# Reordering start-up loads, the norm-1 gain path, and the last head's overlap with the output projection

A Trainium2 kernel in raw Bass, reviewed for correctness before it was run.

## The reference

~~~python
import math
import jax, jax.numpy as jnp
from jax import lax
import numpy as np
D_MODEL = 1024
BATCH = 1
SEQ = 1024
DEPTH = 1
MIX_WIDTH = D_MODEL
ATTN_WIDTH = MIX_WIDTH // 2
POOL_WIDTH = MIX_WIDTH - ATTN_WIDTH
N_DIFF_HEADS = 4
DIFF_HEAD_DIM = ATTN_WIDTH // N_DIFF_HEADS // 2
DIFF_V_DIM = 2 * DIFF_HEAD_DIM
POOL_WINDOWS = (2, 4, 8, 16)
N_POOL_GROUPS = len(POOL_WINDOWS)
POOL_GROUP_DIM = POOL_WIDTH // N_POOL_GROUPS
IN_WIDTH = 3 * ATTN_WIDTH + POOL_WIDTH
FF_MULTIPLE = 256
D_FF = ((8 * D_MODEL + 3 * FF_MULTIPLE - 1) // (3 * FF_MULTIPLE)) * FF_MULTIPLE
Q_BLOCK = 128
NORM_EPS = 1e-5
kernel_name = "hymba_diffattn_multiscale_pool_block"
def rms_norm(x, g):
    xf = x.astype(jnp.float32)
    y = xf * lax.rsqrt(jnp.mean(xf * xf, axis=-1, keepdims=True) + NORM_EPS)
    return (y * g.astype(jnp.float32)).astype(x.dtype)
def lambda_init(layer):
    return 0.8 - 0.6 * math.exp(-0.3 * layer)
def diff_attention(q, k, v, lam):
    seq = q.shape[1]
    scale = DIFF_HEAD_DIM ** -0.5
    q1 = jnp.transpose(q[:, :, :, 0, :], (0, 2, 1, 3)) * scale
    q2 = jnp.transpose(q[:, :, :, 1, :], (0, 2, 1, 3)) * scale
    k1 = jnp.transpose(k[:, :, :, 0, :], (0, 2, 1, 3))
    k2 = jnp.transpose(k[:, :, :, 1, :], (0, 2, 1, 3))
    vh = jnp.transpose(v, (0, 2, 1, 3)).astype(jnp.float32)
    outs = []
    for blk in range(seq // Q_BLOCK):
        start = blk * Q_BLOCK
        end = start + Q_BLOCK
        mask = jnp.arange(end)[None, :] <= (start + jnp.arange(Q_BLOCK))[:, None]
        s1 = jnp.einsum('bhqd,bhkd->bhqk', q1[:, :, start:end], k1[:, :, :end]).astype(jnp.float32)
        s2 = jnp.einsum('bhqd,bhkd->bhqk', q2[:, :, start:end], k2[:, :, :end]).astype(jnp.float32)
        s1 = jnp.where(mask, s1, -jnp.inf)
        s2 = jnp.where(mask, s2, -jnp.inf)
        attn = jax.nn.softmax(s1, axis=-1) - lam * jax.nn.softmax(s2, axis=-1)
        outs.append(jnp.einsum('bhqk,bhkv->bhqv', attn, vh[:, :, :end]))
    o = jnp.concatenate(outs, axis=2)
    return jnp.transpose(o, (0, 2, 1, 3)).astype(v.dtype)
def causal_multiscale_pool(u, pool_w, pool_scale):
    seq = u.shape[1]
    pos_count = (jnp.arange(seq) + 1)[None, :, None]
    ys = []
    for g, w in enumerate(POOL_WINDOWS):
        ug = u[..., g * POOL_GROUP_DIM:(g + 1) * POOL_GROUP_DIM].astype(jnp.float32)
        cs = jnp.cumsum(ug, axis=1)
        prev = jnp.pad(cs, ((0, 0), (w, 0), (0, 0)))[:, :seq]
        count = jnp.minimum(pos_count, w).astype(jnp.float32)
        resid = (cs - prev) / count - ug
        ys.append(jnp.einsum('bsc,cd->bsd', resid, pool_w[g].astype(jnp.float32)))
    y = jnp.concatenate(ys, axis=-1) * pool_scale.astype(jnp.float32)
    return y.astype(u.dtype)
def setup_inputs(seed: int = 0) -> dict:
    key = jax.random.key(seed)
    ks = jax.random.split(key, 14)
    f32 = jnp.float32
    def nrm(k, shape, fan_in):
        return jax.random.normal(k, shape, f32) * (fan_in ** -0.5)
    def gain(k, shape):
        return 1.0 + 0.02 * jax.random.normal(k, shape, f32)
    return {
        "x": jax.random.normal(ks[0], (BATCH, SEQ, D_MODEL), f32),
        "norm1_g": gain(ks[1], (DEPTH, D_MODEL)),
        "w_in": nrm(ks[2], (DEPTH, D_MODEL, IN_WIDTH), D_MODEL),
        "lam_qk": 0.1 * jax.random.normal(ks[3], (DEPTH, 4, DIFF_HEAD_DIM), f32),
        "subln_g": gain(ks[4], (DEPTH, DIFF_V_DIM)),
        "pool_w": nrm(ks[5], (DEPTH, N_POOL_GROUPS, POOL_GROUP_DIM, POOL_GROUP_DIM), POOL_GROUP_DIM),
        "pool_scale": gain(ks[6], (DEPTH, POOL_WIDTH)),
        "w_out": nrm(ks[7], (DEPTH, MIX_WIDTH, D_MODEL), MIX_WIDTH),
        "norm2_g": gain(ks[8], (DEPTH, D_MODEL)),
        "w_gate": nrm(ks[9], (DEPTH, D_MODEL, D_FF), D_MODEL),
        "w_up": nrm(ks[10], (DEPTH, D_MODEL, D_FF), D_MODEL),
        "w_down": nrm(ks[11], (DEPTH, D_FF, D_MODEL), D_FF),
        "final_g": gain(ks[12], (D_MODEL,)),
    }
def reference(x, norm1_g, w_in, lam_qk, subln_g, pool_w, pool_scale, w_out,
              norm2_g, w_gate, w_up, w_down, final_g):
    bsz, seq, _ = x.shape
    for layer in range(DEPTH):
        lam0 = lambda_init(layer)
        h = rms_norm(x, norm1_g[layer])
        proj = jnp.einsum('bsd,de->bse', h, w_in[layer])
        q = proj[..., :ATTN_WIDTH].reshape(bsz, seq, N_DIFF_HEADS, 2, DIFF_HEAD_DIM)
        k = proj[..., ATTN_WIDTH:2 * ATTN_WIDTH].reshape(bsz, seq, N_DIFF_HEADS, 2, DIFF_HEAD_DIM)
        v = proj[..., 2 * ATTN_WIDTH:3 * ATTN_WIDTH].reshape(bsz, seq, N_DIFF_HEADS, DIFF_V_DIM)
        u = proj[..., 3 * ATTN_WIDTH:]
        lq = lam_qk[layer].astype(jnp.float32)
        lam = (jnp.exp(jnp.sum(lq[0] * lq[1])) - jnp.exp(jnp.sum(lq[2] * lq[3])) + lam0)
        a = diff_attention(q, k, v, lam)
        a = (rms_norm(a, subln_g[layer]) * (1.0 - lam0)).reshape(bsz, seq, ATTN_WIDTH)
        p = causal_multiscale_pool(u, pool_w[layer], pool_scale[layer])
        mixed = jnp.concatenate([a, p], axis=-1)
        x = x + jnp.einsum('bse,ed->bsd', mixed, w_out[layer])
        h2 = rms_norm(x, norm2_g[layer])
        gate = jnp.einsum('bsd,df->bsf', h2, w_gate[layer])
        up = jnp.einsum('bsd,df->bsf', h2, w_up[layer])
        x = x + jnp.einsum('bsf,fd->bsd', jax.nn.silu(gate) * up, w_down[layer])
    return rms_norm(x, final_g)
_drawn_inputs = setup_inputs
def setup_inputs(seed=0):
    import zlib
    import numpy as np
    out = dict(_drawn_inputs(seed))
    spreads = {}
    factors = {'lam_qk': 8.0, 'subln_g': 5.884, 'pool_scale': 5.288, 'norm2_g': 5.004, 'final_g': 2.894}
    for name, (base, spread) in spreads.items():
        noise = np.random.default_rng([zlib.crc32(name.encode()), seed]).standard_normal(out[name].shape)
        drawn = base * np.exp(spread * noise) if base else spread * noise
        out[name] = __import__('jax').numpy.asarray(drawn.astype(out[name].dtype))
    for name, factor in factors.items():
        out[name] = (out[name] * factor).astype(out[name].dtype)
    return out
~~~

## The kernel before

This version passed the check below.

Parts that the change does not touch are left out, as marked.

~~~python
import math
from contextlib import ExitStack
import concourse.bass as bass
from concourse import mybir
F32 = mybir.dt.float32
F32R = mybir.dt.float32r
ALU = mybir.AluOpType
ACT = mybir.ActivationFunctionType
ENG = mybir.EngineType
P = 128
BANK = 512
POOL_WINDOWS = (2, 4, 8, 16)
NORM_EPS = 1e-5
LAMBDA_INIT = 0.8 - 0.6 * math.exp(-0.3 * 0)
MASKED = -1.0e30
LOWEST = -3.0e38
DMA_SCRATCH = 1024
KIB = 1024
def hybrid_block(nc, x, norm1_g, w_in, lam_qk, subln_g, pool_w, pool_scale, w_out,
                 norm2_g, w_gate, w_up, w_down, final_g, out):
    _, SEQ, D = x.shape
    HD = lam_qk.shape[2]
    VD = subln_g.shape[1]
    POOL = pool_scale.shape[1]
    G = POOL // P
    ATTN = D - POOL
    H = ATTN // VD
    FF = w_gate.shape[2]
    NT = SEQ // P
    KD = D // P
    NF = FF // P
    STEPS = NF // 2
    HALF = SEQ // 2
    assert VD == P == 2 * HD and HALF == BANK and D == 2 * BANK and NT == KD == 8 and H == G == 4
    assert NF % 2 == 0 and STEPS % 2 == 1
    SCALE = HD ** -0.5
    with ExitStack() as ctx:
        def sem(name):
            return ctx.enter_context(nc.semaphore(name))
# ... lines 40 to 43 left out
        RC = R3 + 48 * KIB
# ... lines 45 to 74 left out
        PAD = max(POOL_WINDOWS)
# ... lines 76 to 118 left out
        PS = ctx.enter_context(nc.psum_tensor("PS", [P, 8, BANK], F32))
        def bank(b):
            return PS[:, b, :]
        def blocks(b, n=4):
            return PS[:, b, 0:n * P].rearrange("p (n c) -> p n c", c=P)
        x_in_here = [sem(f"x_in_here{t}") for t in range(NT)]
        x2_here = [sem(f"x2_here{i}") for i in range(NT // 2)]
# ... lines 126 to 135 left out
        poolc = sem("poolc")
        xn_ready = sem("xn_ready")
        g1_mm, g1_set = sem("g1_mm"), sem("g1_set")
        tr1, tr1_hi, tr1_lo = sem("tr1"), sem("tr1_hi"), sem("tr1_lo")
        whi, wlo = sem("whi"), sem("wlo")
# ... lines 141 to 162 left out
        BLK_PW = G + 1
        def blk_qkv(h, c):
            return G + 1 + 3 * h + c + 1
        BLKS = G + 1 + 3 * H
        def t_groups(qt):
            n = qt + 1
            return [("T", qt, k0, min(4, n - k0)) for k0 in range(0, n, 4)]
        V0, V1 = ("V", 0, 0, 4), ("V", 1, 4, 4)
        def t_of_step(h, s):
            groups = t_groups(s - 2) if s >= 2 else []
            if s == 1:
                groups = [V0]
            if s == V1_STEP[h]:
                groups = groups + [V1]
            return groups
        V1_STEP = [4] * (H - 1) + [7]
        T_SEQ = [(h, g) for h in range(H) for s in range(NT + 2) for g in t_of_step(h, s)]
        def t_index(h, group):
            return T_SEQ.index((h, group))
        def last_group(h, kind, n):
            return max(i for i, (head, g) in enumerate(T_SEQ) if head == h and g[0] == kind and g[1] == n) + 1
        def tr1_bank(t, j):
            return 4 + 2 * (t % 2) + j
        QK_BANK = (7, 0, 3, 7)
        def v_bank(h, half):
            return 1 if half and h + 1 < H else 7
        def y_bank(g, half):
            return ((6, 1), (4, 5))[g % 2][half]
        NPAIR = NT // 2
        WO_ORDER = list(range(H, KD)) + list(range(H))
        def o_bank(t, half):
            return (2 * (t % 4) + half + 7) % 8
        def tr2_bank(t, j):
            return o_bank(t, j) if t < NT - 2 else 4 + 2 * (t % 2) + j
        def wo_slot(n):
            return (n + 3) % 4
        block = ctx.enter_context(nc.Block())
        @block.sync
        def _(sp):
            xt = x[0].rearrange("(t p) d -> p t d", p=P)
            w_in_v = w_in[0].rearrange("(k p) n -> p k n", p=P)
            w_out_v = w_out[0].rearrange("(k p) n -> p k n", p=P)
            gate_v = w_gate[0].rearrange("(k p) n -> p k n", p=P)
            up_v = w_up[0].rearrange("(k p) n -> p k n", p=P)
            down_v = w_down[0].rearrange("(f p) n -> p f n", p=P)
            slot = [w_raw[:, c, :].rearrange("p (k n) -> p k n", k=KD) for c in range(4)]
            def load_x(t):
                sp.dma_start(x_in[:, t, :], xt[:, t, :]).then_inc(x_in_here[t], 16)
            def load_in(c, col):
                sp.dma_start(slot[c], w_in_v[:, :, col:col + P]).then_inc(raw_here[c], 16)
            sp.dma_start(g1_in[0:1, :], norm1_g[0:1, :]).then_inc(g1_here, 16)
            load_x(0)
            load_x(1)
            load_x(2)
            load_in(0, 3 * ATTN)
            load_x(3)
            load_in(1, 3 * ATTN + P)
            load_x(4)
            load_x(5)
            load_in(2, 3 * ATTN + 2 * P)
            load_x(6)
            load_in(3, 3 * ATTN + 3 * P)
            load_x(7)
            sp.dma_start(pw_raw[:, :, :], pool_w[0].rearrange("g c n -> c g n")).then_inc(pw_here, 16)
            sp.dma_start(lam_in[:, :, :], lam_qk[0:1, :, :].to_broadcast([P, 4, HD])).then_inc(small_here, 16)
            sp.dma_start(subln_c[:, 0:1], subln_g.rearrange("a (d b) -> (a d) b", b=1)).then_inc(small_here, 16)
            for g in range(G):
                sp.dma_start(pscale_c[:, g:g + 1], pool_scale[0].rearrange("(g p b) -> g p b", p=P, b=1)[g])\
                  .then_inc(small_here, 16)
            sp.dma_start(g2_row[:, :], norm2_g[0:1, :].to_broadcast([P, D])).then_inc(g2_here, 16)
            for h in range(H):
                for c in range(3):
                    sp.wait_ge(wlo, blk_u(c) if h == 0 else blk_qkv(h - 1, c))
                    load_in(c, c * ATTN + h * P)
            for n, e in enumerate(WO_ORDER):
                if n == 0:
                    sp.wait_ge(wlo, blk_u(3))
                elif n < 4:
                    sp.wait_ge(wlo, blk_qkv(H - 1, wo_slot(n)))
                else:
# ... lines 243 to 277 left out
        def _(gp):
# ... lines 279 to 299 left out
            def pow_x(t):
                gp.wait_ge(sq1, t + 1)
                link(nc.gpsimd.tensor_scalar(ms[:, t:t + 1], ss1[:, t:t + 1], 1.0 / D, NORM_EPS, ALU.mult, ALU.add))
                nc.gpsimd.tensor_tensor(rs1[:, t:t + 1], ms[:, t:t + 1], mhalf[:, 0:1], ALU.pow).then_inc(pow1, 1)
            for t in range(4):
# ... lines 305 to 359 left out
        def _(act):
# ... lines 361 to 410 left out
            def qk_high(h, n):
                act.wait_ge(qk_mm, 4 * h + n + 1)
                dst = (q_hi, k_hi)[n % 2]
                nc.scalar.copy(dst[:, (n // 2) * HALF:(n // 2 + 1) * HALF], bank(QK_BANK[n])).then_inc(qk_hi, 1)
            act.wait_ge(xn_ready, NT)
            for n in range(G):
                u_copy(n)
# ... lines 418 to 432 left out
            def v_copy(h, half):
                act.wait_ge(v_mm, 2 * h + half + 1)
                if h:
                    act.wait_ge(t_mm, last_group(h - 1, "V", half))
                elif half == 0:
                    act.wait_ge(res_lo_ready, G)
                nc.scalar.copy(vT[:, half * HALF:(half + 1) * HALF], bank(v_bank(h, half))).then_inc(v_raw, 1)
            def t_high(h, group):
                kind, n, k0, nb = group
                i = t_index(h, group)
# ... lines 443 to 453 left out
            def exps(h, s):
                n = NT * h + s
                L = (s + 1) * P
                act.wait_ge(nb_ready, n + 1)
                for r in range(2):
                    nc.scalar.activation(prob[:, s % 2, r, 0:L], prob[:, s % 2, r, 0:L], ACT.Exp,
                                         bias=nbias[:, s % 2, r:r + 1], scale=SCALE,
                                         accum_out=lsum[:, s % 2, r:r + 1]).then_inc(exp_done, 1)
            def o_square(h, j):
                n = NPAIR * h + j
                act.wait_ge(pv_mm, n + 1)
                if n:
                    act.wait_ge(ss_mm, n)
                nc.scalar.activation(o_sq[:, :], PS[:, 6, 0:2 * P], ACT.Square).then_inc(osq_ready, 1)
            def o_rsqrt(h, j):
                n = NPAIR * h + j
                act.wait_ge(ss_mm, n + 1)
                if n:
                    act.wait_ge(mix_ready, n)
                nc.scalar.activation(o_rstd[:, :], PS[:, 6, 2 * P:4 * P], ACT.Ln, bias=eps_c[:, 0:1],
                                     scale=1.0 / VD).then_inc(ln_done, 1)
                act.wait_ge(ln_done, n + 1)
                nc.scalar.activation(o_rstd[:, :], o_rstd[:, :], ACT.Exp, scale=-0.5).then_inc(rstd_ready, 1)
            def wout_high(n):
                e, c = WO_ORDER[n], wo_slot(n)
                count = (1 if c == 3 else 1 + H) + 1 + (n >= 4)
# ... lines 480 to 486 left out
                if t == 2:
                    act.wait_ge(v_mm, 2 * H)
                act.wait_ge(mix_ready, NPAIR * (H - 1) + t // 2 + 1)
                if t >= 4:
                    act.wait_ge(o_mm, 4 * (t // 2 - 1))
                nc.scalar.copy(w_hi[:, t % 4, :].rearrange("p (e n) -> p e n", e=KD),
                               mixT[:, :, t * P:(t + 1) * P]).then_inc(mx_hi, 1)
            act.wait_ge(eps_set, 1)
            for h in range(H):
                if h:
                    for g in t_of_step(h - 1, 8):
                        t_high(h - 1, g)
                    o_square(h - 1, 2)
                qk_high(h, 1)
                if h:
                    for g in t_of_step(h - 1, 9):
                        t_high(h - 1, g)
                    o_rsqrt(h - 1, 2)
                else:
                    res_high(3)
                    y_copy(2)
                for s in range(NT):
                    if h == H - 1 and s == 6:
                        wout_high(0)
                    if s >= 2:
                        for g in t_of_step(h, s):
                            if not (g == V1 and s == 7):
                                t_high(h, g)
                    if s in (5, 7):
                        o_rsqrt(h, (s - 5) // 2)
                    exps(h, s)
                    if s == 0:
                        v_copy(h, 0)
                        if h:
                            o_square(h - 1, 3)
                        else:
                            y_copy(3)
                    if s == 1:
                        qk_high(h, 2)
                        if h:
                            o_rsqrt(h - 1, 3)
                        t_high(h, V0)
                    if s == 2:
                        qk_high(h, 3)
                    if s == (3 if h + 1 < H else 6):
                        v_copy(h, 1)
                    if s in (4, 6):
                        o_square(h, (s - 4) // 2)
                    if h + 1 < H:
                        if s == 2:
                            act.wait_ge(qk_mm, 4 * h + 3)
                            split_hi(0, 3 + h)
                        if s == 3:
                            act.wait_ge(qk_mm, 4 * h + 4)
                            split_hi(1, 3 + h)
                        if s == 4:
                            act.wait_ge(v_mm, 2 * h + 2)
                            split_hi(2, 3 + h)
                        if s == 7:
                            qk_high(h + 1, 0)
                    else:
                        if s == 5:
                            mix_high(0)
                        if s == 6:
                            wout_high(1)
                        if s == 7:
                            mix_high(1)
                            wout_high(2)
                            t_high(h, V1)
            h = H - 1
            for g in t_of_step(h, 8):
                t_high(h, g)
            wout_high(3)
            o_square(h, 2)
            for g in t_of_step(h, 9):
                t_high(h, g)
            wout_high(4)
            o_rsqrt(h, 2)
            wout_high(5)
            o_square(h, 3)
            wout_high(6)
            o_rsqrt(h, 3)
            wout_high(7)
            mix_high(2)
            mix_high(3)
            def square_x2(t):
                act.wait_ge(x2_add, 2 * t + 2)
                if t >= 2:
                    act.wait_ge(tr2, 2 * (t - 1))
                nc.scalar.activation(xn2[:, t % 2, :], x2[:, t, :], ACT.Square, accum_out=ss2[:, t:t + 1]).then_inc(sq2, 1)
            def hi_x2(t):
                for j in range(2):
                    act.wait_ge(tr2, 2 * t + j + 1)
                    act.wait_ge(mx_lo, t + 1)
                    nc.scalar.copy(h2T_hi[:, 4 * j:4 * j + 4, t * P:(t + 1) * P],
                                   blocks(tr2_bank(t, j))).then_inc(tr2_hi, 1)
            def gu_high(s, c):
                act.wait_ge(raw_here[c], (s + FIRST_GU[c]) * 16)
                nc.scalar.copy(w_hi[:, c, :], w_raw[:, c, :]).then_inc(fw_hi, 1)
            def dn_high_last():
                act.wait_ge(dn_here, 16 * STEPS)
                act.wait_ge(gu_mm, 8 * (STEPS - 1) + 4)
                nc.scalar.copy(w_hi[:, 0:2, :], dn_raw[:, :, :]).then_inc(fd_hi, 1)
            def dn_high(s):
                act.wait_ge(dn_here, s * 16 + 16)
                nc.scalar.copy(dn_hi[:, :, :], dn_raw[:, :, :]).then_inc(fd_hi, 1)
            FIRST_GU = [1 + H + sum(wo_slot(n) == c for n in range(KD)) + 1 for c in range(3)] \
# ... lines 594 to 606 left out
            def gate_up(s, c, half, slot):
                n = 2 * c + half
                act.wait_ge(gu_mm, s * 8 + 2 * n + 1)
                if not (isinstance(s, int) and s == 0 and n < 2):
                    act.wait_ge(gated_ready, s * 4 + n - 1)
                nc.scalar.activation(silu_g[:, n % 2, :], bank(2 * half), ACT.Silu).then_inc(silu_done, 1)
                act.wait_ge(gated_ready, s * 4 + n + 1)
                nc.scalar.copy(act_hi[:, slot, c, half * HALF:(half + 1) * HALF], gated[:, n % 2, :]).then_inc(act_hi_ready, 1)
            def ff_act(s, slot, first=False, last=False):
                for c in range(2):
                    for half in range(2):
                        if first and c == 0 and half == 0:
                            hi_x2(NT - 2)
                            hi_x2(NT - 1)
# ... lines 621 to 627 left out
                if last:
                    dn_high_last()
                    return
                if not first:
                    act.wait_ge(d_mm, s * 16)
                dn_high(s)
            act.wait_ge(o_mm, 4 * NPAIR)
            ff_act(0, 0, first=True)
            with nc.Fori(0, STEPS // 2 - 1, engines=[ENG.Activation]) as i:
                ff_act(i * 2 + 1, 1)
                ff_act(i * 2 + 2, 0)
            ff_act(STEPS - 2, 1)
            ff_act(STEPS - 1, 0, last=True)
            for t in range(NT):
                for half in range(2):
                    act.wait_ge(d_free, 4 + 16 * (STEPS - 1) + 2 * t + half + 1)
                    n = 2 * t + half
                    if n >= 2:
                        act.wait_ge(sq3, n - 1)
                    nc.scalar.activation(gated[:, n % 2, :], x2[:, t, half * BANK:(half + 1) * BANK], ACT.Square,
                                         accum_out=ss3[:, n:n + 1]).then_inc(sq3, 1)
        @block.vector
        def _(ve):
            chain = [0]
            def link(ins):
                chain[0] += 1
                ins.then_inc(dvec, 1)
                ve.wait_ge(dvec, chain[0])
            def x_norm(t):
                ve.wait_ge(x_in_here[t], 16)
                ve.wait_ge(pow1, t + 1)
                if t >= 2:
                    ve.wait_ge(tr1, 2 * t - 2)
                nc.vector.scalar_tensor_tensor(out=xn[:, t % 2, :], in0=x_in[:, t, :], scalar=rs1[:, t:t + 1],
                                               in1=g1_row[:, :], op0=ALU.mult, op1=ALU.mult).then_inc(xn_ready, 1)
            def lo_x(t):
                for j in range(2):
                    ve.wait_ge(tr1_hi, 2 * t + j + 1)
                    cols = slice(t * P, (t + 1) * P)
                    nc.vector.tensor_tensor(hT_lo[:, 4 * j:4 * j + 4, cols], blocks(tr1_bank(t, j)),
                                            hT_hi[:, 4 * j:4 * j + 4, cols].bitcast(F32),
                                            ALU.subtract).then_inc(tr1_lo, 1)
            ve.wait_ge(g1_mm, 2)
            nc.vector.tensor_copy(g1_row[:, :], PS[:, 0:2, :].rearrange("p b n -> p (b n)")).then_inc(g1_set, 1)
            ve.wait_ge(g1_set, 1)
            x_norm(0)
            for t in range(1, NT):
                if t != 4:
                    x_norm(t)
                lo_x(t - 1)
                if t == 4:
                    x_norm(4)
            lo_x(NT - 1)
            ve.wait_ge(small_here, 16 * (2 + G))
            for r in range(2):
                link(nc.vector.tensor_tensor(lam_pr[:, r, :], lam_in[:, 2 * r, :], lam_in[:, 2 * r + 1, :], ALU.mult))
                nc.vector.reduce_sum(lam_sum[:, r:r + 1], lam_pr[:, r, :], mybir.AxisListType.X).then_inc(dvec, 1)
                chain[0] += 1
            ve.wait_ge(dvec, chain[0])
            link(nc.vector.tensor_scalar(subln_c[:, 1:2], subln_c[:, 0:1], 1.0 - LAMBDA_INIT, None, ALU.mult))
            nc.vector.memset(fix[:, :], 0.0).then_inc(lam_ready, 1)
            def pooling(g):
                w = POOL_WINDOWS[g]
                u = mixT[:, H + g, :]
                ve.wait_ge(u_raw, G + g + 1)
                link(nc.vector.tensor_copy(win[0][:, PAD:PAD + 1], u[:, 0:1]))
                link(nc.vector.tensor_tensor(win[0][:, PAD + 1:PAD + SEQ], u[:, 1:SEQ], u[:, 0:SEQ - 1], ALU.add))
                a, reach = 0, 2
                while reach < w:
                    link(nc.vector.tensor_tensor(win[1 - a][:, PAD:PAD + SEQ], win[a][:, PAD:PAD + SEQ],
                                                 win[a][:, PAD - reach:PAD + SEQ - reach], ALU.add))
                    a, reach = 1 - a, 2 * reach
                link(nc.vector.tensor_tensor(fix[:, 0:w - 1], win[a][:, PAD:PAD + w - 1], inv_cnt[:, 0:w - 1], ALU.mult))
                link(nc.vector.tensor_tensor(resid[g % 2][:, 0:w - 1], fix[:, 0:w - 1], u[:, 0:w - 1], ALU.subtract))
                nc.vector.scalar_tensor_tensor(out=resid[g % 2][:, w - 1:SEQ], in0=win[a][:, PAD + w - 1:PAD + SEQ],
                                               scalar=1.0 / w, in1=u[:, w - 1:SEQ], op0=ALU.mult,
                                               op1=ALU.subtract).then_inc(res_ready, 1)
                ve.wait_ge(res_ready, g + 1)
# ... lines 706 to 726 left out
            def mask_max(h, s):
                n = NT * h + s
                L = (s + 1) * P
# ... lines 730 to 732 left out
                for r in range(2):
                    nc.vector.tensor_tensor_reduce(
                        out=prob[:, s % 2, r, 0:L],
                        in0=PS[:, 2 * r:2 * r + 2, :].rearrange("p b n -> p (b n)")[:, 0:L],
                        in1=mask[:, SEQ - L:SEQ], scale=1.0, scalar=LOWEST, op0=ALU.add, op1=ALU.max,
                        accum_out=smax[:, s % 2, r:r + 1]).then_inc(s_read, 1)
                ve.wait_ge(s_read, 2 * n + 2)
                nc.vector.tensor_scalar(nbias[:, s % 2, :], smax[:, s % 2, :], -SCALE, None, ALU.mult).then_inc(nb_ready, 1)
            def combine(h, s):
                n = NT * h + s
                L = (s + 1) * P
                ve.wait_ge(exp_done, 2 * n + 2)
                link(nc.vector.reciprocal(rsum[:, s % 2, :], lsum[:, s % 2, :]))
                link(nc.vector.tensor_scalar(prob[:, s % 2, 1, 0:L], prob[:, s % 2, 1, 0:L], rsum[:, s % 2, 1:2],
                                             neg_lam[:, 0:1], ALU.mult, ALU.mult))
                nc.vector.scalar_tensor_tensor(out=prob[:, s % 2, 0, 0:L], in0=prob[:, s % 2, 0, 0:L],
                                               scalar=rsum[:, s % 2, 0:1], in1=prob[:, s % 2, 1, 0:L],
                                               op0=ALU.mult, op1=ALU.add).then_inc(att_ready, 1)
            def o_norm(h, j):
                n = NPAIR * h + j
                ve.wait_ge(rstd_ready, n + 1)
                nc.vector.scalar_tensor_tensor(out=mixT[:, h, j * 2 * P:(j + 1) * 2 * P], in0=PS[:, 6, 0:2 * P],
                                               scalar=subln_c[:, 1:2], in1=o_rstd[:, :], op0=ALU.mult,
                                               op1=ALU.mult).then_inc(mix_ready, 1)
            def mix_low(t):
                ve.wait_ge(mx_hi, t + 1)
                nc.vector.tensor_tensor(w_lo[:, t % 4, :].rearrange("p (e n) -> p e n", e=KD),
# ... lines 760 to 776 left out
            for h in range(H):
                if h:
                    combine(h - 1, NT - 1)
                    for g in t_of_step(h - 1, 8):
                        t_low(h - 1, g)
                qk_low(h, 1)
                if h:
                    for g in t_of_step(h - 1, 9):
                        t_low(h - 1, g)
                    o_norm(h - 1, 2)
                else:
                    res_low(3)
                for s in range(NT):
                    mask_max(h, s)
                    if s:
                        combine(h, s - 1)
                    if s in (5, 7):
                        o_norm(h, (s - 5) // 2)
                    if s >= 2:
                        for g in t_of_step(h, s):
                            if not (g == V1 and s == 7):
                                t_low(h, g)
                    if s == 1:
                        qk_low(h, 2)
                        if h:
                            o_norm(h - 1, 3)
                        t_low(h, V0)
                    if s == 2:
                        qk_low(h, 3)
                    if s == NT - 1 and h + 1 < H:
                        qk_low(h + 1, 0)
                    if h == H - 1 and s == 6:
                        mix_low(0)
            h = H - 1
            mix_low(1)
            t_low(h, V1)
            combine(h, NT - 1)
            for g in t_of_step(h, 8) + t_of_step(h, 9):
                t_low(h, g)
            o_norm(h, 2)
            o_norm(h, 3)
            mix_low(2)
            mix_low(3)
            def x2_norm(t):
                ve.wait_ge(pow2, t + 1)
                nc.vector.scalar_tensor_tensor(out=xn2[:, t % 2, :], in0=x2[:, t, :], scalar=rs2[:, t:t + 1],
                                               in1=g2_row[:, :], op0=ALU.mult, op1=ALU.mult).then_inc(xn2_ready, 1)
            def lo_x2(t):
                for j in range(2):
                    ve.wait_ge(tr2_hi, 2 * t + j + 1)
                    cols = slice(t * P, (t + 1) * P)
                    nc.vector.tensor_tensor(h2T_lo[:, 4 * j:4 * j + 4, cols],
                                            blocks(tr2_bank(t, j)),
                                            h2T_hi[:, 4 * j:4 * j + 4, cols].bitcast(F32),
                                            ALU.subtract).then_inc(tr2_lo if t < NT - 2 else d_free, 1)
            ve.wait_ge(g2_here, 16)
            for p in range(NPAIR):
                ve.wait_ge(x2_here[p], 16)
                for i in range(2):
                    for half in range(2):
                        t = 2 * p + i
                        cols = slice(half * BANK, (half + 1) * BANK)
# ... lines 839 to 841 left out
                if p + 2 < NPAIR:
                    mix_low(2 * p + 4)
                    mix_low(2 * p + 5)
                x2_norm(2 * p)
                x2_norm(2 * p + 1)
# ... lines 847 to 849 left out
            def gate_up(s, c, half, slot):
# ... lines 851 to 853 left out
                nc.vector.tensor_tensor(gated[:, n % 2, :], silu_g[:, n % 2, :], bank(2 * half + 1),
                                        ALU.mult).then_inc(gated_ready, 1)
                ve.wait_ge(act_hi_ready, s * 4 + (n + 1))
                cols = slice(half * HALF, (half + 1) * HALF)
                nc.vector.tensor_tensor(act_lo[:, slot, c, cols], gated[:, n % 2, :],
                                        act_hi[:, slot, c, cols].bitcast(F32), ALU.subtract).then_inc(act_ready, 1)
            def add_down(s, t, half):
# ... lines 861 to 863 left out
                nc.vector.tensor_tensor(x2[:, t, cols], bank(4 + n % 4), x2[:, t, cols], ALU.add).then_inc(d_free, 1)
            def ff_gate(s, slot, first=False):
                for c in range(2):
                    for half in range(2):
                        if first and c == 0 and half == 0:
                            lo_x2(NT - 2)
                            lo_x2(NT - 1)
                        gate_up(s, c, half, slot)
            def ff_down(s):
                for t in range(NT):
                    for half in range(2):
                        add_down(s, t, half)
            ff_gate(0, 0, first=True)
            with nc.Fori(0, STEPS // 2 - 1, engines=[ENG.DVE]) as i:
                ff_gate(i * 2 + 1, 1)
# ... lines 879 to 885 left out
            def y_norm(t):
                ve.wait_ge(pow3, t + 1)
                nc.vector.scalar_tensor_tensor(out=x2[:, t, :], in0=x2[:, t, :], scalar=rs3[:, t:t + 1],
                                               in1=gf_row[:, :], op0=ALU.mult, op1=ALU.mult).then_inc(y_ready, 1)
            ve.wait_ge(gf_here, 16)
            for t in range(NT):
# ... lines 892 to 895 left out
            for half in range(2):
                cols = slice(half * BANK, (half + 1) * BANK)
                ve.wait_ge(pow3, NT)
                nc.vector.scalar_tensor_tensor(out=x2[:, NT - 1, cols], in0=x2[:, NT - 1, cols],
                                               scalar=rs3[:, NT - 1:NT], in1=gf_row[:, cols], op0=ALU.mult,
                                               op1=ALU.mult).then_inc(y_ready, 1)
        @block.tensor
        def _(pe):
# ... lines 904 to 907 left out
            Q_PARTS = {3: (0, 2), 4: (2, 3), 5: (3, 5), 6: (5, 6), 7: (6, 8)}
            V_PARTS = {3: (0, 2), 4: (2, 4), 5: (4, 6), 6: (6, 8)}
            K_SPLIT = 6
# ... lines 911 to 917 left out
            def x_tile(t):
                pe.wait_ge(xn_ready, t + 1)
                for j in range(2):
                    if t >= 2:
# ... lines 922 to 940 left out
            for t in range(4):
                x_tile(t)
            pe.wait_ge(g1_set, 1)
            pe.wait_ge(tr1_lo, 8)
            u_group(0)
# ... lines 946 to 992 left out
            def scores(h, s):
                n = NT * h + s
                L = (s + 1) * P
# ... lines 996 to 1004 left out
                for k0 in range(0, L, BANK):
                    w = min(BANK, L - k0)
                    ks = slice(k0, k0 + w)
                    for a, b, first, last in ((q_hi, k_hi, True, False), (q_hi, k_lo, False, False),
                                              (q_lo, k_hi, False, True)):
                        for r in range(2):
                            rows = slice(r * HD, (r + 1) * HD)
                            mm = nc.tensor.matmul(PS[:, 2 * r + k0 // BANK, 0:w], a[rows, qs], b[rows, ks],
                                                  start=first, stop=last)
                mm.then_inc(s_mm, 1)
            def transposes(h, group):
                kind, n, k0, nb = group
                i = t_index(h, group)
                if i >= 2:
                    pe.wait_ge(t_lo, i - 1)
                elif i == 0:
                    pe.wait_ge(y_out, 2 * G)
                if kind == "V":
# ... lines 1023 to 1030 left out
                tr.then_inc(t_mm, 1)
            def values(h, j):
                n = NPAIR * h + j
                if n:
                    pe.wait_ge(mix_ready, n)
                pe.wait_ge(t_lo, max(last_group(h, "T", 2 * j + 1), last_group(h, "V", 1 if j >= 2 else 0)))
                for kb in range(2 * j + 2):
                    c0 = 0 if kb <= 2 * j else P
                    mm = three(PS[:, 6, c0:2 * P], v_hi[:, kb, :], v_lo[:, kb, :], attT_hi[:, kb, c0:2 * P],
                               attT_lo[:, kb, c0:2 * P], kb == 0, kb == 2 * j + 1)
                mm.then_inc(pv_mm, 1)
            def square_sum(h, j):
                n = NPAIR * h + j
                pe.wait_ge(osq_ready, n + 1)
                nc.tensor.matmul(PS[:, 6, 2 * P:4 * P], ones[:, :], o_sq[:, :], start=True, stop=True).then_inc(ss_mm, 1)
            pe.wait_ge(ones_set, 1)
            qk_part(0, 0)
            y_group(0)
            y_group(1)
            for h in range(H):
                if h:
                    qk_part(h, 1, 0, K_SPLIT)
                    for g in t_of_step(h - 1, 8):
                        transposes(h - 1, g)
                    values(h - 1, 2)
                    qk_part(h, 1, K_SPLIT, KD)
                    for g in t_of_step(h - 1, 9):
                        transposes(h - 1, g)
                    square_sum(h - 1, 2)
# ... lines 1060 to 1062 left out
                for s in range(NT):
                    scores(h, s)
                    if s >= 2:
                        for g in t_of_step(h, s):
                            if not (g == V1 and s == 7):
                                transposes(h, g)
                    if s == 0:
                        v_part(h, 0)
                        if h:
                            values(h - 1, 3)
                        else:
                            y_group(3)
# ... lines 1075 to 1081 left out
                    if h + 1 < H:
                        if s == 3:
                            v_part(h, 1)
                        if s in Q_PARTS:
                            qk_part(h + 1, 0, *Q_PARTS[s])
                    elif s in V_PARTS:
                        v_part(h, 1, *V_PARTS[s])
                    if s in (4, 6):
                        values(h, (s - 4) // 2)
                    if s in (5, 7):
                        square_sum(h, (s - 5) // 2)
            def out_project(t, n):
                e = WO_ORDER[n]
                if t < 2:
# ... lines 1096 to 1098 left out
                    cols = slice(half * BANK, (half + 1) * BANK)
                    mm = three(bank(o_bank(t, half)), w_hi[:, t % 4, es], w_lo[:, t % 4, es],
                               wout_hi[:, e, cols], wout_lo[:, e, cols], n == 0, n == KD - 1)
                    if n == KD - 1:
                        mm.then_inc(o_mm, 1)
            def x2_tiles(p):
                if p == NPAIR - 1:
                    pe.wait_ge(x2_add, 2 * NT)
                for t in (2 * p, 2 * p + 1):
                    pe.wait_ge(xn2_ready, t + 1)
                    for j in range(2):
                        b = tr2_bank(t, j)
                        for k in range(4):
                            kk = 4 * j + k
                            tr = nc.tensor.transpose(bank(b)[:, k * P:(k + 1) * P], xn2[:, t % 2, kk * P:(kk + 1) * P],
                                                     ident[:, :])
                        tr.then_inc(tr2, 1)
            h = H - 1
            pe.wait_ge(v_raw, 2 * H)
            pe.wait_ge(s_read, 2 * NT * H - 1)
            pe.wait_ge(mx_lo, 1)
            out_project(0, 0)
            out_project(0, 1)
            transposes(h, V1)
            for g in t_of_step(h, 8):
                transposes(h, g)
            pe.wait_ge(s_read, 2 * NT * H)
            pe.wait_ge(mx_lo, 2)
            out_project(1, 0)
            values(h, 2)
            out_project(1, 1)
            for g in t_of_step(h, 9):
                transposes(h, g)
            square_sum(h, 2)
            for n in (2, 3):
                out_project(0, n)
                out_project(1, n)
            values(h, 3)
            for n in (4, 5):
                out_project(0, n)
                out_project(1, n)
            square_sum(h, 3)
            for n in (6, 7):
                out_project(0, n)
                out_project(1, n)
            for p in range(1, NPAIR):
                pe.wait_ge(mx_lo, 2 * p + 2)
                if p == 1:
                    pe.wait_ge(t_lo, len(T_SEQ))
                    pe.wait_ge(mix_ready, H * NPAIR)
                else:
                    pe.wait_ge(tr2_lo, 4 * (p - 1))
                for n in range(KD):
                    if n == KD // 2:
                        x2_tiles(p - 1)
                    out_project(2 * p, n)
                    out_project(2 * p + 1, n)
            def gate_up(s, c, half, kinds=range(2)):
                n = 2 * c + half
                if not (isinstance(s, int) and s == 0 and n < 2):
                    pe.wait_ge(gated_ready, s * 4 + (n - 1))
                for kind in kinds:
# ... lines 1161 to 1204 left out
_INS = ["x", "norm1_g", "w_in", "lam_qk", "subln_g", "pool_w", "pool_scale", "w_out",
        "norm2_g", "w_gate", "w_up", "w_down", "final_g"]
def kernel(**inputs):
# ... lines 1208 to 1213 left out
    for name in _INS:
        a = _np.ascontiguousarray(inputs[name])
        arrays[f"in_{name}_dram"] = a
        args.append(nc.dram_tensor(f"in_{name}_dram", a.shape, _mybir.dt.from_np(a.dtype), kind="ExternalInput").ap())
    shape = _np.shape(inputs["x"])
    args.append(nc.dram_tensor("out_0_dram", shape, _mybir.dt.float32, kind="ExternalOutput").ap())
# ... lines 1220 to 1223 left out
~~~

## The change

The change shortens two stretches where engines wait on each other. At the start, the fourth x tile is loaded ahead of the first weight block, and the first two normalisations take the broadcast gain straight from PSUM, so the copy to SBUF leaves the critical path. Around the last attention head, the output-weight splits on the scalar engine, the mix splits on the vector engine, and the transposes, value products and output-projection matmuls on the tensor engine are re-interleaved. Each engine then has independent work while another finishes.

~~~diff
--- before.py
+++ after.py
@@ -213,10 +213,10 @@
             sp.dma_start(g1_in[0:1, :], norm1_g[0:1, :]).then_inc(g1_here, 16)
             load_x(0)
             load_x(1)
             load_x(2)
+            load_x(3)
             load_in(0, 3 * ATTN)
-            load_x(3)
             load_in(1, 3 * ATTN + P)
             load_x(4)
             load_x(5)
             load_in(2, 3 * ATTN + 2 * P)
@@ -507,12 +507,16 @@
                     y_copy(2)
                 for s in range(NT):
                     if h == H - 1 and s == 6:
                         wout_high(0)
+                    if h == H - 1 and s == 7:
+                        wout_high(2)
                     if s >= 2:
                         for g in t_of_step(h, s):
                             if not (g == V1 and s == 7):
                                 t_high(h, g)
+                    if h == H - 1 and s == 6:
+                        wout_high(1)
                     if s in (5, 7):
                         o_rsqrt(h, (s - 5) // 2)
                     exps(h, s)
                     if s == 0:
@@ -527,12 +531,12 @@
                             o_rsqrt(h - 1, 3)
                         t_high(h, V0)
                     if s == 2:
                         qk_high(h, 3)
+                    if s in (4, 6):
+                        o_square(h, (s - 4) // 2)
                     if s == (3 if h + 1 < H else 6):
                         v_copy(h, 1)
-                    if s in (4, 6):
-                        o_square(h, (s - 4) // 2)
                     if h + 1 < H:
                         if s == 2:
                             act.wait_ge(qk_mm, 4 * h + 3)
                             split_hi(0, 3 + h)
@@ -546,14 +550,11 @@
                             qk_high(h + 1, 0)
                     else:
                         if s == 5:
                             mix_high(0)
-                        if s == 6:
-                            wout_high(1)
                         if s == 7:
+                            t_high(h, V1)
                             mix_high(1)
-                            wout_high(2)
-                            t_high(h, V1)
             h = H - 1
             for g in t_of_step(h, 8):
                 t_high(h, g)
             wout_high(3)
@@ -562,12 +563,12 @@
                 t_high(h, g)
             wout_high(4)
             o_rsqrt(h, 2)
             wout_high(5)
+            wout_high(6)
+            wout_high(7)
             o_square(h, 3)
-            wout_high(6)
             o_rsqrt(h, 3)
-            wout_high(7)
             mix_high(2)
             mix_high(3)
             def square_x2(t):
                 act.wait_ge(x2_add, 2 * t + 2)
@@ -652,28 +653,31 @@
             def link(ins):
                 chain[0] += 1
                 ins.then_inc(dvec, 1)
                 ve.wait_ge(dvec, chain[0])
-            def x_norm(t):
+            def x_norm(t, gains=g1_row[:, :]):
                 ve.wait_ge(x_in_here[t], 16)
                 ve.wait_ge(pow1, t + 1)
                 if t >= 2:
                     ve.wait_ge(tr1, 2 * t - 2)
                 nc.vector.scalar_tensor_tensor(out=xn[:, t % 2, :], in0=x_in[:, t, :], scalar=rs1[:, t:t + 1],
-                                               in1=g1_row[:, :], op0=ALU.mult, op1=ALU.mult).then_inc(xn_ready, 1)
+                                               in1=gains, op0=ALU.mult, op1=ALU.mult).then_inc(xn_ready, 1)
             def lo_x(t):
                 for j in range(2):
                     ve.wait_ge(tr1_hi, 2 * t + j + 1)
                     cols = slice(t * P, (t + 1) * P)
                     nc.vector.tensor_tensor(hT_lo[:, 4 * j:4 * j + 4, cols], blocks(tr1_bank(t, j)),
                                             hT_hi[:, 4 * j:4 * j + 4, cols].bitcast(F32),
                                             ALU.subtract).then_inc(tr1_lo, 1)
             ve.wait_ge(g1_mm, 2)
-            nc.vector.tensor_copy(g1_row[:, :], PS[:, 0:2, :].rearrange("p b n -> p (b n)")).then_inc(g1_set, 1)
-            ve.wait_ge(g1_set, 1)
-            x_norm(0)
+            g1_psum = PS[:, 0:2, :].rearrange("p b n -> p (b n)")
+            x_norm(0, g1_psum)
             for t in range(1, NT):
-                if t != 4:
+                if t == 1:
+                    x_norm(1, g1_psum)
+                    nc.vector.tensor_copy(g1_row[:, :], g1_psum).then_inc(g1_set, 1)
+                    ve.wait_ge(g1_set, 1)
+                elif t != 4:
                     x_norm(t)
                 lo_x(t - 1)
                 if t == 4:
                     x_norm(4)
@@ -807,11 +811,11 @@
                         qk_low(h + 1, 0)
                     if h == H - 1 and s == 6:
                         mix_low(0)
             h = H - 1
-            mix_low(1)
             t_low(h, V1)
             combine(h, NT - 1)
+            mix_low(1)
             for g in t_of_step(h, 8) + t_of_step(h, 9):
                 t_low(h, g)
             o_norm(h, 2)
             o_norm(h, 3)
@@ -1119,21 +1123,23 @@
             pe.wait_ge(mx_lo, 1)
             out_project(0, 0)
             out_project(0, 1)
             transposes(h, V1)
-            for g in t_of_step(h, 8):
-                transposes(h, g)
+            first, second = t_of_step(h, 8)
+            transposes(h, first)
+            out_project(0, 2)
+            transposes(h, second)
+            values(h, 2)
             pe.wait_ge(s_read, 2 * NT * H)
             pe.wait_ge(mx_lo, 2)
             out_project(1, 0)
-            values(h, 2)
             out_project(1, 1)
             for g in t_of_step(h, 9):
                 transposes(h, g)
             square_sum(h, 2)
-            for n in (2, 3):
-                out_project(0, n)
-                out_project(1, n)
+            out_project(1, 2)
+            for i in range(2):
+                out_project(i, 3)
             values(h, 3)
             for n in (4, 5):
                 out_project(0, n)
                 out_project(1, n)
~~~

## The check

The check is the build for the chip, then a run in the instruction-level simulator with its race detector on. The run must end, and the outputs must be finite and agree with the reference within bounds. The ways it can end:

A. it passes
B. a data race: two accesses to the same memory (SBUF, PSUM or DRAM) that nothing orders, a PSUM bank conflict among them
C. a semaphore race: a wait that different increments can meet, or an increment or clear that is not ordered with a wait and can change what the wait sees
D. deadlock or hang: instructions wait on each other for ever, whether the build finds the cycle, the simulator stops, or the run times out
E. NaN or inf turns up in an output or on the way
F. wrong values: finite, but they differ from the reference by more than the check allows
G. a read of memory that was never written or still holds another tile's data, or an access out of bounds
H. the build refuses the kernel: no space, an operand or instruction that the hardware rules do not allow, or a check of the builder such as low-precision accumulation
I. the chip stops the program with an error

## The review, before the run

**Start-up gain path.** `x_norm(0, g1_psum)` and `x_norm(1, g1_psum)` read PSUM banks 0 and 1 after `ve.wait_ge(g1_mm, 2)`.
- Before that it waits on `xn_ready` up to 4 (through `x_tile(3)`) and on `g1_set`, so both reads and the copy are finished.
- The transposes meanwhile use `tr1_bank`, banks 4 to 7.
- `g1_row` is first read by `x_norm(2)`, after `ve.wait_ge(g1_set, 1)`.
- There is one PSUM tensor input per instruction, which the Trainium skill's PSUM page permits. Shape and dtype are unchanged.
- The loop still calls each `x_norm` once, with t=4 after `lo_x(3)`.

**Load order.** `load_x(3)` and `load_in(0, ...)` signal different semaphores and neither waits.

**Split counts.** `wout_high` still runs 0 to 7 in order, so `wo_hi` and `wo_lo` keep their meaning. Loads 1 to 3 wait only on last-head weight splits made during head 2. Loads 4 to 7 should wait on the low split four blocks earlier, so hoisting 6 and 7 ahead of `o_square(h, 3)` adds no visible cycle.

**Destination reuse.** `wout_hi` may overlay `hT`, which `v_part(h, 1, 6, 8)` still reads at s=6.
- Blocks 0 and 1 are e=4 and e=5. At s=5, `o_rsqrt(h, 0)` waits for `ss_mm` 13, which the tensor engine issues after `v_part(h, 1, 4, 6)`. If `wout_hi` overlays `hT` slice for slice, slices 4 and 5 are free.
- Block 2 (e=6) follows the s=6 `v_copy`, which waits `v_mm` 8.

**s=6 swap on the scalar engine.** `o_square(h, 1)` waits `pv_mm` 14. The tensor engine issues `values(h, 1)` after the V part that `v_copy` needs, and waits for `v_raw` 8 only in the epilogue. No cycle.

**Epilogue, tensor engine.**
- `t_of_step(h, 8)` is `t_groups(6)`, seven blocks, so exactly two groups unpack.
- Call V1's sequence index v. The first T6 group (v+1) waits `t_lo` ≥ v and the second (v+2) waits `t_lo` ≥ v+1, which is V1's low half.
- `t_low(h, V1)` is now first on the vector engine, and `t_high(h, V1)` precedes `mix_high(1)`. V1's transpose needs `mx_lo` 1, `v_raw` 8, `s_read` 63, `t_lo` ≥ v−1 and blocks 0 and 1, all produced earlier.
- `out_project(0, 2)` needs `wo_lo` for block 2, whose high half is now made at the start of s=7.
- `values(h, 2)` waits `mix_ready` 14 and V1's `t_lo`. Neither depends on `mx_lo` 2, and `s_read` 64 comes before both on the vector engine, so moving it ahead of those waits is sound. If T6's high halves wait for this `pv_mm`, it still comes after both T6 transposes, as before.
- `mix_low(1)` after `combine` needs `mx_hi` 2, which the scalar engine issues before T6. The tensor engine asks for `mx_lo` 2 only after `values(h, 2)`.

**Banks.** `out_project(0, ·)` uses 7 and 0; `out_project(1, ·)` uses 1 and 2, still behind `s_read` 64. Values use 6, ordered by `mix_ready` 14 after `o_norm(h, 1)`. No open accumulation shares these banks.

**Accumulation.** Tiles 0 and 1 each still receive n = 0 to 7 once, in order, so start and stop flags and rounding are unchanged.

**Tail.** `square_sum(h, 3)` waits `osq_ready` 16, now behind `wout_high(7)`. That chain needs low splits 0 to 3 and DMA, not `square_sum`.

**Least trusted.** The earlier `wout_high` calls, because the overlay map and their inner waits are not shown. An omitted user could also treat `wo_lo` as proof that `o_rsqrt(h, 3)` had run. Nothing visible does.

Chances: A 0.85, B 0.06, C 0.01, D 0.04, E 0.005, F 0.01, G 0.01, H 0.01, I 0.005.

Forecast: A

## The result

The version passed the check.

## Which parts matter

Each of these was run through the same check:

- the change without its part at lines 217 to 511 (from `load_in(0, 3 * ATTN)`) of the kernel before: deadlocked ("DeadlockException: Deadlock detected! / simulate(): machine quiescent with 38 timeline(s) still parked — deadlock: /   core 0 I-1068: parked on SemWait { wait: SyncWait { sync_type: semaphore, id: 163, ant_name: Some("pv_mm"), wait_mode: sem_ge_imm, wait_value: Some(15), wait_reg: None }, receive_overhead_ns: 8 }")
- the change without its part at lines 671 to 814 (from `nc.vector.tensor_copy(g1_row[:, :], PS[:, 0:2, :].rearrange("p b n -> `) of the kernel before: passed the check

## Why

**The call that decides it.** The tensor engine now issues `out_project(0, 2)` between `transposes(h, first)` and `transposes(h, second)`, ahead of `values(h, 2)`. It needs output-weight block 2. The scalar engine makes that block's high half with `wout_high(2)`, now at the start of s = 7, before the last `exps`, `t_high(h, V1)`, `mix_high(1)` and the step-8 `t_high` calls.

**The run without lines 217 to 511.** That part holds the `load_x(3)` move and the inserted `wout_high(2)`. The deletion of the old `wout_high(2)` lies further down and stays applied, so in that run block 2's high half is made nowhere. It deadlocked with an instruction parked on `pv_mm` 15, which comes from `values(h, 2)`: n = 4·3 + 2 = 14, and the value waited for is n + 1.

- Code order on the tensor engine: `transposes(h, first)`, `out_project(0, 2)`, `transposes(h, second)`, `values(h, 2)`.
- Code order on the scalar engine: step-8 `t_high` calls, `wout_high(3)`, `o_square(h, 2)`.

The holder is most likely `out_project(0, 2)`, waiting for a low split whose high half never comes. The parked `pv_mm` waiter is then probably a step-8 `t_high`. Those calls put query tile 6 into the columns of `attT_hi` where `values(h, 2)` reads tile 4, so a wait for 15 is needed there. Had the scalar engine got as far as `o_square(h, 2)`, the second step-8 transpose would be done, `out_project(0, 2)` would have passed, and nothing visible would hold `values(h, 2)`. The message prints one of 38 parked timelines, and the waits inside `t_high` and `out_project` are left out, so this is inference.

The same chain shows a slip that would hurt: `wout_high(2)` placed after the step-8 `t_high` calls would probably close a real cycle (not run).

**Gain from PSUM.** `x_norm(0, g1_psum)` and `x_norm(1, g1_psum)` follow `ve.wait_ge(g1_mm, 2)`. The transposes of the x tiles land in banks 4 to 7, where `lo_x` reads them through `tr1_bank`. `pe.wait_ge(g1_set, 1)` still stands before `u_group(0)`, and `g1_set` comes after both reads and the copy. `x_norm(2)` reads `g1_row` only after `ve.wait_ge(g1_set, 1)`. Dropping that wait would leave a same-engine read after write unordered (not run).

**`mix_low(1)`.** It waits for `mx_hi` 2, which `mix_high(1)` gives before the step-8 `t_high` calls. The run without lines 671 to 814 puts it back before `t_low(h, V1)` and restores the old gain copy, and it passed. Neither is needed for correctness. `transposes(h, V1)` comes earlier on the tensor engine than any wait for `mx_lo` 2, so both orders resolve.

**Banks.** `out_project(0, ·)` writes banks 7 and 0 after `s_read` 63, when the bank 0 and 1 scores are read. `out_project(1, ·)` writes 1 and 2 and stays behind `s_read` 64. `values` writes bank 6 after `mix_ready` 14. Tiles 0 and 1 each still receive n = 0 to 7 once, in order.

**Not settled.** No run isolates the `load_x(3)` move, the hoisted `wout_high(6)` and `wout_high(7)`, or the `o_square` and `v_copy` swap. They passed only together with other parts of the change: in the whole change and in the run without lines 671 to 814. The address map that decides when `wout_hi` may be written is left out.

## On a chip

The pass shows ordering and values in the simulator; whether the reordering saves time on a chip is not run and rests on nothing shown. The PSUM page of the Trainium skill says two engines in one bank and quadrant at once raise an error, so the bank separation above, which rests on the visible semaphore waits, must also hold under real timing.

## The review in hindsight

The forecast was right. The deciding step was "`out_project(0, 2)` needs `wo_lo` for block 2, whose high half is now made at the start of s=7", together with counting `wout_high` as 0 to 7 in order. The run that lost that call deadlocked at `pv_mm` 15.

One real weakness: the review named the relevant link only as an aside, "If T6's high halves wait for this pv_mm, it still comes after both T6 transposes, as before". It did not join this to the newly inserted `out_project(0, 2)`, which now stands before `values(h, 2)`. Joined, they suggest that block 2's high half must be made before the step-8 `t_high` calls, a condition the review did not state. The place it trusted least, the earlier `wout_high` calls, was the right neighbourhood, but its reasons were the overlay map, the inner waits not shown and a possible omitted user of `wo_lo`, and not this ordering.

The bank numbers and the `mix_low(1)` argument agree with the passing runs.

## What to carry to other kernels

When a consumer is hoisted on one engine, find its producer on the other and check that no wait ahead of the producer, on its own engine or reached through another engine's signal, depends on work that now follows the consumer. Count every call that a move deletes against the call it inserts: here, deletion without insertion deadlocked. The parked semaphore can belong to a later product on the stalled engine, so walk back through that engine's code order to find what holds it.
